# A change to a kernel

A Trainium2 kernel in Tile. Each change is traced through the code before it is run; then its result is given, and at the end why.

## The inputs

From the reference program:

~~~python
D_MODEL = 1024
BATCH = 1
SEQ = 2048
DEPTH = 1
CHUNK = 64
N_META = 16
Q_BLOCK = 128
D_MIX = D_MODEL
D_POOL = D_MIX // 2
POOL_WINDOWS = (2, 4, 8, 16)
N_POOL_GROUPS = len(POOL_WINDOWS)
POOL_GROUP = D_POOL // N_POOL_GROUPS
N_HEADS = 4
QK_NOPE = 128
QK_ROPE = 64
V_HEAD = 128
D_ATTN = N_HEADS * V_HEAD
Q_LORA = 256
KV_LORA = 128
ROPE_THETA = 10000.0
EPS = 1e-6
SPLIT_POINTS = (D_POOL, 2 * D_POOL, 2 * D_POOL + Q_LORA,
                2 * D_POOL + Q_LORA + KV_LORA,
                2 * D_POOL + Q_LORA + KV_LORA + QK_ROPE)
D_IN = 2 * D_POOL + Q_LORA + KV_LORA + QK_ROPE + D_ATTN
kernel_name = "hymba_pool_mla_hybrid"
_drawn_inputs = setup_inputs
def setup_inputs(seed: int = 0) -> dict:
    key = jax.random.key(seed)
    ks = jax.random.split(key, 16)
    f32 = jnp.float32
    def nrm(k, shape, scale):
        return jax.random.normal(k, shape, f32) * scale
    return {
        "x": nrm(ks[0], (BATCH, SEQ, D_MODEL), 1.0),
        "meta_tokens": nrm(ks[1], (N_META, D_MODEL), 1.0),
        "norm_g": 1.0 + nrm(ks[2], (DEPTH, D_MODEL), 0.02),
        "w_in": nrm(ks[3], (DEPTH, D_MODEL, D_IN), D_MODEL ** -0.5),
        "q_norm_g": 1.0 + nrm(ks[4], (DEPTH, Q_LORA), 0.02),
        "w_q_b": nrm(ks[5], (DEPTH, Q_LORA, N_HEADS * (QK_NOPE + QK_ROPE)), Q_LORA ** -0.5),
        "kv_norm_g": 1.0 + nrm(ks[6], (DEPTH, KV_LORA), 0.02),
        "w_kv_b": nrm(ks[7], (DEPTH, KV_LORA, N_HEADS * (QK_NOPE + V_HEAD)), KV_LORA ** -0.5),
        "pool_w": nrm(ks[8], (DEPTH, N_POOL_GROUPS, POOL_GROUP, POOL_GROUP), POOL_GROUP ** -0.5),
        "pool_scale": 1.0 + nrm(ks[9], (DEPTH, D_POOL), 0.02),
        "w_out": nrm(ks[10], (DEPTH, D_MIX, D_MODEL), D_MIX ** -0.5),
        "final_norm_g": 1.0 + nrm(ks[11], (D_MODEL,), 0.02),
    }
def setup_inputs(seed=0):
    import zlib
    import numpy as np
    out = dict(_drawn_inputs(seed))
    spreads = {}
    factors = {'meta_tokens': 5.875,
     'norm_g': 5.569,
     'q_norm_g': 8.0,
     'kv_norm_g': 8.0,
     'pool_scale': 8.0,
     'final_norm_g': 2.827}
    for name, (base, spread) in spreads.items():
        noise = np.random.default_rng([zlib.crc32(name.encode()), seed]).standard_normal(out[name].shape)
        drawn = base * np.exp(spread * noise) if base else spread * noise
        out[name] = __import__('jax').numpy.asarray(drawn.astype(out[name].dtype))
    for name, factor in factors.items():
        out[name] = (out[name] * factor).astype(out[name].dtype)
    return out
~~~

## The kernel

This version passes the check below.

~~~python
from contextlib import ExitStack
import numpy as np
import concourse.bass as bass
import concourse.tile as tile
from concourse import mybir
from concourse.masks import make_identity
F32 = mybir.dt.float32
F32R = mybir.dt.float32r
F16 = mybir.dt.float16
AF = mybir.ActivationFunctionType
ALU = mybir.AluOpType
AX = mybir.AxisListType
P = 128
D = 1024
SEQ = 2048
META = 16
L = SEQ + META
H = 4
CH = 64
NCH = SEQ // CH
KT = D // P
NJ = (L + P - 1) // P
G = 256
NG = SEQ // G
EPS = 1e-6
ALPHA = float(192.0 ** -0.5)
WINDOWS = (2, 4, 8, 16)
SP = float(2.0 ** 14)
SV = float(2.0 ** 8)
UNSCALE = float(2.0 ** -23)
KLO = 1024
A_ROWS = (0, 1, 1, 1, 1, 1, 1, 1, 1, 1, 1, 1, 1)
A_BUFS = (2, 2, 4)
A_LAG = (2, 0)
B1_BUFS = (2, 2, 4)
B1_LAG = (3, 1)
B2_BUFS = (2, 2, 4)
B2_LAG = (3, 1)
NS = 6
HL_PIECE = 512
QB = "m"
HOIST = 2
XAT = 1
WDVE = (10, 0, 0)
STRICT = 0
WPIECE = 256
ORDER = (5, 6, 7, 4)
QG0 = 14
QP = 3
QP2 = 15
C1W = 2
C1_AT = 12
def f(ap):
    return ap.bitcast(F32)
def hymba(tc, hT, hcat, tab, w_tok, w_m, w_out, wqT, wqr, wkT, wv, pool_w,
          gains, gkv, gfin, out):
    nc = tc.nc
    es = ExitStack()
    PSUM = bass.MemoryType.PSUM
    def open_pool(name, bufs=1, side=None, space=None):
        kw = dict(name=name, bufs=bufs)
        if not space:
            kw["reuse_waits"] = "tile"
        if side:
            kw["side"] = side
        if space:
            kw["space"] = space
        cm = tc.tile_pool(**kw)
        return cm, cm.__enter__()
    def close_pool(cm):
        cm.__exit__(None, None, None)
    ps_cm, psp = open_pool("psp", space=PSUM)
    def bank(tag, name):
        return psp.tile([P, 512], F32, name=name, tag=tag, bufs=NS if tag == "s" else 8 - NS)
    dr_cm, drp = open_pool("drp", space=bass.MemoryType.DRAM)
    const_cm, cp = open_pool("const", side="left")
    ident = cp.tile([P, P], F32, name="ident")
    make_identity(nc, ident)
    expo = cp.tile([P, 2], F32, name="expo")
    nc.gpsimd.memset(expo, -0.5)
    inv2 = cp.tile([P, 2], F32, name="inv2")
    nc.gpsimd.memset(inv2[:, 0:1], 1.0 / 256.0)
    nc.gpsimd.memset(inv2[:, 1:2], 1.0 / 128.0)
    gains_t = cp.tile([P, KT + 2 + 1 + H], F32, name="gains_t")
    nc.scalar.dma_start(out=gains_t, in_=gains)
    gin_t, gq_t, gkv_t, psc_t = gains_t[:, 0:8], gains_t[:, 8:10], gains_t[:, 10:11], gains_t[:, 11:15]
    warm = cp.tile([P, 1], F32, name="warm")
    nc.scalar.activation(out=warm, in_=expo[:, 0:1], func=AF.Exp)
    psh_t = cp.tile([P, H], F32, name="psh_t")
    nc.vector.tensor_scalar(out=psh_t, in0=psc_t, scalar1=0.5, scalar2=None, op0=ALU.mult)
    rall = cp.tile([P, 18], F32, name="rall")
    nc.gpsimd.memset(rall, 1.0)
    ca_cm, cap = open_pool("ca", side="left")
    kv_cm, kv = open_pool("kv", side="left")
    klo = kv.tile([P, 2, 2, KLO + META], F32R, name="klo")
    kx_cm, kx = open_pool("kx", side="right")
    khi = kx.tile([P, 2, 2, L - KLO], F32R, name="khi", tag="khi", bufs=1, padded_shape=[P, 2, 2, 1088])
    vh = kv.tile([P, NJ, P], F16, name="vh")
    vl = kv.tile([P, NJ, P], F16, name="vl")
    nc.gpsimd.memset(vh[:, NJ - 1, :], 0.0)
    nc.gpsimd.memset(vl[:, NJ - 1, :], 0.0)
    weh = kv.tile([P, 2, H, P], F32R, name="weh")
    wel = kv.tile([P, 2, H, P], F32R, name="wel")
    wrh = kv.tile([P, 2, G], F32R, name="wrh")
    wrl = kv.tile([P, 2, G], F32R, name="wrl")
    wvh = kv.tile([P, H, P], F32R, name="wvh")
    wvl = kv.tile([P, H, P], F32R, name="wvl")
    gqa = kv.tile([P, 2], F32, name="gqa")
    gks = kv.tile([P, 1], F32, name="gks")
    q_cm, qp = open_pool("qp", side="left")
    a_cm, ap = open_pool("ph0", side="right")
    s_cm, at = open_pool("attA", side="right")
    xb = {}
    def load_tile(j, parts=1):
        c0 = j * P
        T = min(P, L - c0)
        raw = ap.tile([P, KT, P], F32, name=f"raw{j}", tag="raw", bufs=2)
        xb[j] = (T, raw)
        kk = KT // parts
        for k in range(0, KT, kk):
            nc.sync.dma_start(out=raw[:, k:k + kk, :T], in_=hT[:, k:k + kk, c0:c0 + T])
            yield
    def load_rest(j):
        c0 = j * P
        T, raw = xb[j]
        xt = ap.tile([P, D], F32, name=f"xt{j}", tag="xt", bufs=2)
        nc.sync.dma_start(out=xt[:T], in_=hcat[c0:c0 + T, :])
        tb = ap.tile([P, 2, 64], F32, name=f"tb{j}", tag="tb", bufs=3)
        nc.sync.dma_start(out=tb[:T], in_=tab[c0:c0 + T].rearrange("t (a b) -> t a b", a=2))
        xb[j] = (T, raw, xt, tb)
    wth = ap.tile([P, KT, 448], F32R, name="wth")
    wtl = ap.tile([P, KT, 448], F32R, name="wtl")
    first = [load_tile(0, 4), load_tile(1, 4)]
    for k in range(0, KT, 2):
        wpool, wtag, wbufs = ((ap, "xt", 2), (qp, "oh", 1), (ap, "xt", 2), (qp, "ol", 1))[k // 2]
        wraw = wpool.tile([P, 2, 448], F32, name=f"wraw{k}", tag=wtag, bufs=wbufs, padded_shape=[P, 2, 512])
        if k == 0:
            nc.sync.dma_start(out=wraw[:, 0], in_=w_tok[:, 0])
            for x in first:
                next(x)
            nc.sync.dma_start(out=wraw[:, 1], in_=w_tok[:, 1])
        else:
            nc.sync.dma_start(out=wraw, in_=w_tok[:, k:k + 2])
            for x in first:
                next(x)
        for e in range(2):
            nc.scalar.mul(out=wth[:, k + e], in_=wraw[:, e], mul=gin_t[:, k + e:k + e + 1])
            nc.vector.scalar_tensor_tensor(out=wtl[:, k + e], in0=wraw[:, e], scalar=gin_t[:, k + e:k + e + 1],
                                           in1=f(wth[:, k + e]), op0=ALU.mult, op1=ALU.subtract)
    load_rest(0)
    load_rest(1)
    cq = {}
    def cq_parts(t0, n):
        parts = []
        t = max(t0, META)
        while t < t0 + n:
            r = t - META
            s = r // 512
            e = min(t0 + n, META + (s + 1) * 512)
            if s not in cq:
                cq[s] = cap.tile([P, 2, 512], F32, name=f"cq{s}", tag="ca", bufs=5)
            parts.append((s, r - s * 512, t - t0, e - t))
            t = e
        return parts
    p0 = {}
    def phase0(js):
        for j in js:
            p0[j] = (ap.tile([P, KT, P], F32R, name=f"xh{j}", tag="xh", bufs=2),
                     ap.tile([P, KT, P], F32R, name=f"xl{j}", tag="xl", bufs=2),
                     bank("s", f"tok{j}"))
        kk = 8 // len(js) // len(js)
        for k in range(0, KT, kk):
            for j in js:
                T, raw = xb[j][:2]
                xh, xl, ps = p0[j]
                nc.scalar.copy(out=xh[:, k:k + kk, :T], in_=raw[:, k:k + kk, :T])
                nc.vector.tensor_sub(out=xl[:, k:k + kk, :T], in0=raw[:, k:k + kk, :T], in1=f(xh[:, k:k + kk, :T]))
        for k in range(KT):
            for j in js:
                T = xb[j][0]
                xh, xl, ps = p0[j]
                for i, (a, w) in enumerate(((xh, wth), (xh, wtl), (xl, wth))):
                    nc.tensor.matmul(ps[:T, :448], lhsT=a[:, k, :T], rhs=w[:, k], start=k + i == 0, stop=k == KT - 1 and i == 2)
    def post0(j):
        T, raw, xt, tb = xb.pop(j)
        ps = p0.pop(j)[2]
        r = rall[:T, j:j + 1]
        ss = ap.tile([P, 1], F32, name=f"ss{j}", tag="ss", bufs=3)
        nc.scalar.activation(out=xt[:T], in_=xt[:T], func=AF.Square, accum_out=ss[:T])
        nc.gpsimd.tensor_scalar(out=ss[:T], in0=ss[:T], scalar1=1.0 / D, scalar2=EPS, op0=ALU.mult, op1=ALU.add)
        nc.gpsimd.tensor_tensor(out=r, in0=ss[:T], in1=expo[:T, 0:1], op=ALU.pow)
        s2 = ap.tile([P, 256], F32, name=f"s2{j}", tag="s2", bufs=1)
        st = ap.tile([P, 2], F32, name=f"st{j}", tag="st", bufs=3)
        nc.scalar.activation(out=s2[:T], in_=ps[:T, 0:256], func=AF.Square, scale=r, accum_out=st[:T, 0:1])
        nc.scalar.activation(out=s2[:T, :P], in_=ps[:T, 256:384], func=AF.Square, scale=r, accum_out=st[:T, 1:2])
        nc.gpsimd.tensor_tensor(out=st[:T], in0=st[:T], in1=inv2[:T], op=ALU.mult)
        nc.gpsimd.tensor_scalar(out=st[:T], in0=st[:T], scalar1=EPS, scalar2=None, op0=ALU.add)
        nc.gpsimd.tensor_tensor(out=st[:T], in0=st[:T], in1=expo[:T], op=ALU.pow)
        nc.gpsimd.tensor_scalar(out=st[:T], in0=st[:T], scalar1=r, scalar2=1.0, op0=ALU.mult, op1=ALU.mult)
        u = ap.tile([P, 512], F32, name=f"u{j}", tag="u", bufs=2)
        ra = ap.tile([P, 2, 64], F32, name=f"ra{j}", tag="ra", bufs=2)
        kr = ps[:T, 384:448]
        nc.vector.scalar_tensor_tensor(out=ra[:T, 0], in0=kr, scalar=r, in1=tb[:T, 0], op0=ALU.mult, op1=ALU.mult)
        nc.vector.scalar_tensor_tensor(out=ra[:T, 1, 0:32], in0=ps[:T, 416:448], scalar=r, in1=tb[:T, 1, 0:32], op0=ALU.mult, op1=ALU.mult)
        nc.vector.scalar_tensor_tensor(out=ra[:T, 1, 32:64], in0=ps[:T, 384:416], scalar=r, in1=tb[:T, 1, 32:64], op0=ALU.mult, op1=ALU.mult)
        nc.gpsimd.tensor_tensor(out=u[:T, 384:512].rearrange("p (a b) -> p a b", a=2),
                                in0=ra[:T, 0:1].broadcast_to([T, 2, 64]), in1=ra[:T, 1:2].broadcast_to([T, 2, 64]), op=ALU.add)
        nc.vector.tensor_scalar(out=u[:T, 0:256], in0=ps[:T, 0:256], scalar1=st[:T, 0:1], scalar2=None, op0=ALU.mult)
        nc.vector.tensor_scalar(out=u[:T, 256:384], in0=ps[:T, 256:384], scalar1=st[:T, 1:2], scalar2=None, op0=ALU.mult)
        nc.scalar.mul(out=vh[:T, j], in_=u[:T, 256:384], mul=SV)
        nc.vector.scalar_tensor_tensor(out=vl[:T, j], in0=u[:T, 256:384], scalar=SV, in1=vh[:T, j], op0=ALU.mult, op1=ALU.subtract)
        pt = bank("s", f"pt{j}").rearrange("p (a b) -> p a b", a=4)
        for a in range(4):
            nc.tensor.transpose(out=pt[:, a, :T], in_=u[:T, a * P:(a + 1) * P], identity=ident[:T, :T])
        c0 = j * P
        for (s, r0, o2, n2) in cq_parts(c0, T):
            nc.vector.tensor_copy(out=cq[s][:, :, r0:r0 + n2], in_=pt[:, 0:2, o2:o2 + n2])
        for t, b0, b1 in ((klo, 0, KLO + META), (khi, KLO, L)):
            lo, hi = max(c0, b0), min(c0 + T, b1)
            if lo < hi:
                dst, src = t[:, :, :, lo - b0:hi - b0], pt[:, 2:4, lo - c0:hi - c0]
                nc.scalar.copy(out=dst[:, 0], in_=src)
                nc.vector.tensor_sub(out=dst[:, 1], in0=src, in1=f(dst[:, 0]))
    def prep_attention():
        gk_bc = ap.tile([P, P], F32, name="gk_bc", tag="u", bufs=2, padded_shape=[P, 512])
        nc.scalar.dma_start(out=gk_bc, in_=gkv.partition_broadcast(P))
        wk_r = ap.tile([P, H, P], F32, name="wk_r", tag="u", bufs=2)
        nc.scalar.dma_start(out=wk_r, in_=wkT.rearrange("p (h c) -> p h c", h=H))
        wq_r = ap.tile([P, H, 256], F32, name="wq_r", tag="xt", bufs=2)
        nc.scalar.dma_start(out=wq_r, in_=wqT.rearrange("p (h i) -> p h i", h=H))
        wr_r = ap.tile([P, 2, 256], F32, name="wr_r", tag="raw", bufs=2, padded_shape=[P, 2, 512])
        nc.scalar.dma_start(out=wr_r, in_=wqr)
        wv_r = ap.tile([P, H, P], F32, name="wv_r", tag="raw", bufs=2, padded_shape=[P, KT, P])
        nc.scalar.dma_start(out=wv_r, in_=wv.rearrange("p (h d) -> p h d", h=H))
        nc.vector.tensor_scalar(out=gqa, in0=gq_t, scalar1=ALPHA, scalar2=None, op0=ALU.mult)
        nc.vector.tensor_scalar(out=gks, in0=gkv_t, scalar1=UNSCALE, scalar2=None, op0=ALU.mult)
        nc.vector.tensor_tensor(out=wk_r, in0=wk_r, in1=gk_bc.rearrange("p (o c) -> p o c", o=1).broadcast_to([P, H, P]), op=ALU.mult)
        for i in range(2):
            pw = bank("m", f"we{i}").rearrange("p (h c) -> p h c", h=H)
            for h in range(H):
                nc.tensor.matmul(pw[:, h], lhsT=wq_r[:, h, i * P:(i + 1) * P], rhs=wk_r[:, h], start=True, stop=True)
            nc.scalar.mul(out=weh[:, i], in_=pw, mul=gqa[:, i:i + 1])
            nc.vector.scalar_tensor_tensor(out=wel[:, i], in0=pw, scalar=gqa[:, i:i + 1], in1=f(weh[:, i]), op0=ALU.mult, op1=ALU.subtract)
            nc.scalar.mul(out=wrh[:, i], in_=wr_r[:, i], mul=gqa[:, i:i + 1])
            nc.vector.scalar_tensor_tensor(out=wrl[:, i], in0=wr_r[:, i], scalar=gqa[:, i:i + 1], in1=f(wrh[:, i]), op0=ALU.mult, op1=ALU.subtract)
        nc.scalar.mul(out=wvh, in_=wv_r, mul=gks[:, 0:1])
        nc.vector.scalar_tensor_tensor(out=wvl, in0=wv_r, scalar=gks[:, 0:1], in1=f(wvh), op0=ALU.mult, op1=ALU.subtract)
    qs = {}
    def qprep(g):
        c, o = cq[g // 2], (g % 2) * G
        ch = qp.tile([P, 2, G], F32R, name=f"ch{g}", tag="ch", bufs=1)
        cl = qp.tile([P, 2, G], F32R, name=f"cl{g}", tag="cl", bufs=1)
        nc.scalar.copy(out=ch, in_=c[:, :, o:o + G])
        nc.vector.tensor_sub(out=cl, in0=c[:, :, o:o + G], in1=f(ch))
        qh = qp.tile([P, 4, H, CH], F32R, name=f"qh{g}", tag="qh", bufs=2)
        ql = qp.tile([P, 4, H, CH], F32R, name=f"ql{g}", tag="ql", bufs=2)
        qr = qp.tile([P, 4, H, CH], F32R, name=f"qr{g}", tag="qr", bufs=2)
        for hp in range(2):
            ps = bank(QB, f"qa{g}_{hp}").rearrange("p (h c t) -> p h c t", h=2, c=4)
            for h2 in range(2):
                h = 2 * hp + h2
                i = 0
                for k in range(2):
                    for (w, x) in ((weh, ch), (wel, ch), (weh, cl)):
                        nc.tensor.matmul(ps[:, h2].rearrange("p c t -> p (c t)"), lhsT=w[:, k, h], rhs=x[:, k], start=i == 0, stop=i == 5)
                        i += 1
            dst = qh[:, :, 2 * hp:2 * hp + 2].rearrange("p c h t -> p h c t")
            nc.scalar.copy(out=dst, in_=ps)
            nc.vector.tensor_sub(out=ql[:, :, 2 * hp:2 * hp + 2].rearrange("p c h t -> p h c t"), in0=ps, in1=f(dst))
        tb = qp.tile([P, 2, 2, 64], F32, name=f"qtb{g}", tag="qtb", bufs=2)
        nc.sync.dma_start(out=tb, in_=tab[META + g * G:META + (g + 1) * G].rearrange("(s t) (a b) -> t s a b", s=2, a=2))
        ps = bank(QB, f"qp{g}")
        for s in range(2):
            i = 0
            for k in range(2):
                for (x, w) in ((ch, wrh), (ch, wrl), (cl, wrh)):
                    nc.tensor.matmul(ps[:, s * 256:(s + 1) * 256], lhsT=x[:, k, s * P:(s + 1) * P], rhs=w[:, k], start=i == 0, stop=i == 5)
                    i += 1
        p5 = ps.rearrange("p (s h d) -> p s h d", s=2, h=H)
        ra = qp.tile([P, 2, H, 64], F32, name=f"qra{g}", tag="ch", bufs=1)
        rb = qp.tile([P, 2, H, 64], F32, name=f"qrb{g}", tag="cl", bufs=1)
        for s in range(2):
            p4, cos, sin = p5[:, s], tb[:, s, 0:1], tb[:, s, 1:2]
            nc.vector.tensor_tensor(out=ra[:, s], in0=p4, in1=cos.broadcast_to([P, H, 64]), op=ALU.mult)
            nc.vector.tensor_tensor(out=rb[:, s, :, 0:32], in0=p4[:, :, 32:64], in1=sin[:, :, 0:32].broadcast_to([P, H, 32]), op=ALU.mult)
            nc.vector.tensor_tensor(out=rb[:, s, :, 32:64], in0=p4[:, :, 0:32], in1=sin[:, :, 32:64].broadcast_to([P, H, 32]), op=ALU.mult)
            nc.gpsimd.tensor_tensor(out=ra[:, s], in0=ra[:, s], in1=rb[:, s], op=ALU.add)
        pt = bank(QB, f"qt{g}").rearrange("p (s j c t) -> p s j c t", s=2, j=2, c=2)
        for s in range(2):
            for j in range(2):
                nc.tensor.transpose(out=pt[:, s, j].rearrange("p c t -> p (c t)"), in_=ra[:, s, 2 * j:2 * j + 2].rearrange("p a b -> p (a b)"), identity=ident)
        for s in range(2):
            for e in range(2):
                dst = qr[:, 2 * s:2 * s + 2, e::2].rearrange("p c h t -> p h c t")
                src = pt[e * 64:(e + 1) * 64, s]
                nc.scalar.copy(out=dst[0:64], in_=src)
                nc.vector.tensor_sub(out=dst[64:128], in0=src, in1=f(dst[0:64]))
        qs[g] = (qh, ql, qr)
    pts = {}
    seen = []
    lastq = [None]
    def scores(c, p, pool, bufs):
        qh, ql, qr = qs[c // 4]
        cc = c % 4
        n = META + CH * (c + 1)
        npad = (n + P - 1) // P * P
        nmax = META + CH * (bufs[0] + 1)
        ntm = (nmax + P - 1) // P
        blocks = []
        for t, b0, b1 in ((klo, 0, n),) if n <= KLO + META else ((klo, 0, KLO), (khi, KLO, n)):
            m = b1 - b0
            nb = (m + 511) // 512
            per = (m // 16 + nb - 1) // nb * 16
            blocks += [(o + b0, min(per, m - o), t, o) for o in range(0, m, per)]
        nb = len(blocks)
        st = qp.tile([P, 16], F32, name=f"st{c}_{p}", tag="st", bufs=6)
        mx, sm = st[:, 0:nb], st[:, 5:5 + nb]
        nm, tot, rs, ri = st[:, 10:11], st[:, 11:12], st[:, 12:13], st[:, 13:14]
        def q(t, rows=P):
            return t[:rows, cc, 2 * p:2 * p + 2].rearrange("p h t -> p (h t)")
        pss = []
        for bi, (o, w, kt, ko) in enumerate(blocks):
            ps = bank("s", f"s{c}_{p}_{bi}")
            sl = slice(ko, ko + w)
            nc.tensor.matmul(ps[:, :w], lhsT=q(qh), rhs=kt[:, 0, 0, sl], start=True, stop=False)
            nc.tensor.matmul(ps[:, :w], lhsT=q(qh), rhs=kt[:, 1, 0, sl], start=False, stop=False)
            nc.tensor.matmul(ps[:, :w], lhsT=q(ql), rhs=kt[:, 0, 0, sl], start=False, stop=False)
            nc.tensor.matmul(ps[:, :w], lhsT=q(qr), rhs=kt[:, 0, 1, sl], start=False, stop=False)
            lastq[0] = nc.tensor.matmul(ps[:, :w], lhsT=q(qr, 64), rhs=kt[:64, 1, 1, sl], start=False, stop=True)
            if nb > 1:
                nc.vector.reduce_max(out=mx[:, bi:bi + 1], in_=ps[:, :w], axis=AX.X)
            else:
                nc.vector.reduce_max(out=nm, in_=ps[:, :w], axis=AX.X, negate=True)
            pss.append(ps)
        if nb > 1:
            nc.vector.reduce_max(out=nm, in_=mx, axis=AX.X, negate=True)
        def get_pt():
            return pool.tile([P, 2 * npad // P, P], F16, name=f"pt{c}_{p}", tag="pt", bufs=bufs[3], padded_shape=[P, 2 * ntm, P])
        def get_hl():
            return pool.tile([P, 2 * npad], F16, name=f"hl{c}_{p}", tag="hl", bufs=bufs[2], padded_shape=[P, 2 * ntm * P])
        pre = None
        if pool not in seen:
            seen.append(pool)
            pre = (get_pt(), get_hl())
        pr = pool.tile([P, n], F32, name=f"p{c}_{p}", tag="p", bufs=bufs[1], padded_shape=[P, nmax])
        for bi, (o, w, _, _) in enumerate(blocks):
            nc.scalar.activation(out=pr[:, o:o + w], in_=pss[bi][:, :w], func=AF.Exp, bias=nm, accum_out=sm[:, bi:bi + 1])
        if nb > 1:
            nc.vector.reduce_sum(out=tot, in_=sm, axis=AX.X)
        else:
            tot = sm
        nc.vector.reciprocal(out=ri, in_=tot)
        nc.vector.tensor_scalar(out=rs, in0=ri, scalar1=SP, scalar2=None, op0=ALU.mult)
        def finish():
            hf = pre[1] if pre else get_hl()
            hl = hf.rearrange("p (a n) -> p a n", a=2)
            if npad > n:
                nc.gpsimd.memset(hl[:, :, n:], 0.0)
            np_ = max(1, round(n / HL_PIECE))
            step_ = (n // 16 + np_ - 1) // np_ * 16
            for o in range(0, n, step_):
                e = min(n, o + step_)
                nc.gpsimd.tensor_scalar(out=hl[:, 0, o:e], in0=pr[:, o:e], scalar1=ri, scalar2=SP, op0=ALU.mult, op1=ALU.mult)
                nc.vector.scalar_tensor_tensor(out=hl[:, 1, o:e], in0=pr[:, o:e], scalar=rs, in1=hl[:, 0, o:e], op0=ALU.mult, op1=ALU.subtract)
            pt = pre[0] if pre else get_pt()
            nc.sync.dma_start_transpose(out=pt, in_=hf)
            pts[(c, p)] = (pt, npad // P)
        return finish
    og = {}
    attn = {}
    def pv(c, p):
        g = c // 4
        if g not in og:
            og[g] = [qp.tile([P, H, 4, CH], F32R, name=f"oh{g}", tag="oh", bufs=1),
                     qp.tile([P, H, 4, CH], F32R, name=f"ol{g}", tag="ol", bufs=1), 0]
        oh, ol, _ = og[g]
        ps = bank("m", f"o{c}_{p}")
        pt, nt = pts.pop((c, p))
        i = 0
        for t in range(nt):
            for (v, a) in ((vh, 0), (vh, nt), (vl, 0)):
                nc.tensor.matmul(ps[:, :P], lhsT=v[:, t], rhs=pt[:, a + t], start=i == 0, stop=i == 3 * nt - 1)
                i += 1
        src = ps[:, :P].rearrange("p (h t) -> p h t", h=2)
        hs = slice(2 * p, 2 * p + 2)
        nc.scalar.copy(out=oh[:, hs, c % 4], in_=src)
        nc.vector.tensor_sub(out=ol[:, hs, c % 4], in0=src, in1=f(oh[:, hs, c % 4]))
        og[g][2] += 1
        if og[g][2] == 8:
            vproj(g)
    cab = []
    def vproj(g):
        oh, ol, _ = og.pop(g)
        pool = cab[0] if g >= 5 else cap
        t = pool.tile([P, H, G], F32, name=f"at{g}", tag="ca", bufs=3 if g >= 5 else 5)
        for hp in range(2):
            ps = bank("m", f"av{g}_{hp}")
            for h2 in range(2):
                h = 2 * hp + h2
                for i, (w, x) in enumerate(((wvh, oh), (wvl, oh), (wvh, ol))):
                    nc.tensor.matmul(ps[:, h2 * G:(h2 + 1) * G], lhsT=w[:, h], rhs=x[:, h].rearrange("p c t -> p (c t)"), start=i == 0, stop=i == 2)
            nc.scalar.copy(out=t[:, 2 * hp:2 * hp + 2].rearrange("p h t -> p (h t)"), in_=ps)
        attn[g] = t
    pend = []
    fin = []
    def step(c, p, pool, bufs, lag, delay):
        fin.append(scores(c, p, pool, bufs))
        while len(fin) > delay:
            fin.pop(0)()
        pend.append((c, p))
        while len(pend) > lag:
            if STRICT:
                with tc.issue_after(lastq[0].ins):
                    pv(*pend.pop(0))
            else:
                pv(*pend.pop(0))
    def flush():
        while fin:
            fin.pop(0)()
        while pend:
            pv(*pend.pop(0))
    SUBS = [(0, 272)] + [(272 + 256 * i, 256) for i in range(7)]
    MORDER = (0, 4, 1, 5, 2, 6, 3, 7, 8, 9, 10, 11)
    PASSES = ((0,), (1, 2, 3), (4, 5, 6, 7))
    cpools = []
    cnt = {"x": 0, "wr": 0, "wh": 0, "wl": 0}
    xs, wts, mixg, rbcs = {}, {}, {}, {}
    def wtile(tag, cols, dt, name):
        n = cnt[tag]
        cnt[tag] += 1
        pool = cpools[0 if len(cpools) == 1 or n % 4 < 2 else 1]
        return pool.tile([P, cols], dt, name=name, tag=tag, bufs=2, padded_shape=[P, 1088 if tag == "wr" else D])
    def xtile(name):
        n = cnt["x"]
        cnt["x"] += 1
        if n % 4 == 0:
            t = kx.tile([P, 2, 2176], F32R, name=name, tag="khi", bufs=1)[:, :, :2048 + (128 if n == 0 else 0)]
        else:
            t = cpools[1].tile([P, 2, 2048], F32R, name=name, tag=f"y{n % 4}", bufs=1)
        return t[:, 0], t[:, 1]
    def load_x(i):
        o, n = SUBS[i]
        h_, l_ = xtile(f"y{i}")
        xh = h_[:, :KT * n].rearrange("p (k t) -> p k t", k=KT)
        xl = l_[:, :KT * n].rearrange("p (k t) -> p k t", k=KT)
        for k0 in (0, 4):
            raw = wtile("wr", 4 * n, F32, f"yr{i}_{k0}").rearrange("p (k t) -> p k t", k=4)
            nc.sync.dma_start(out=raw, in_=hT[:, k0:k0 + 4, o:o + n])
            for k in range(k0, k0 + 4):
                nc.scalar.mul(out=xh[:, k], in_=raw[:, k - k0], mul=gin_t[:, k:k + 1])
                nc.vector.scalar_tensor_tensor(out=xl[:, k], in0=raw[:, k - k0], scalar=gin_t[:, k:k + 1], in1=f(xh[:, k]),
                                               op0=ALU.mult, op1=ALU.subtract)
        xs[i] = (xh, xl)
        pool, b = (cpools[0], 1) if i == 0 else (cpools[1], 4)
        rbcs[i] = pool.tile([P, n], F32, name=f"rbc{i}", tag="rbc", bufs=b)
        nc.scalar.dma_start(out=rbcs[i], in_=rd[o:o + n].partition_broadcast(P))
    def load_w(ps_, m):
        wr = wtile("wr", D, F32, f"wr{ps_}_{m}")
        nc.sync.dma_start(out=wr, in_=w_m[m])
        wh = wtile("wh", D, F32R, f"wh{ps_}_{m}")
        wl = wtile("wl", D, F32R, f"wl{ps_}_{m}")
        for n, o in enumerate(range(0, D, WPIECE)):
            sl = slice(o, o + WPIECE)
            nc.scalar.copy(out=wh[:, sl], in_=wr[:, sl])
            eng = nc.vector if WDVE[ps_] >> n & 1 else nc.gpsimd
            eng.tensor_tensor(out=wl[:, sl], in0=wr[:, sl], in1=f(wh[:, sl]), op=ALU.subtract)
        wts[(ps_, m)] = (wh.rearrange("p (k c) -> p k c", k=KT), wl.rearrange("p (k c) -> p k c", k=KT))
    def mproj(ps_, m, i):
        o, n = SUBS[i]
        sk = n - G if m >= 4 else 0
        wh, wl = wts[(ps_, m)]
        xh, xl = xs[i]
        ps = bank("s", f"mp{i}_{m}")
        e = 0
        for k in range(KT):
            for (a, x) in ((wh, xh), (wl, xh), (wh, xl)):
                nc.tensor.matmul(ps[:, :n - sk], lhsT=a[:, k], rhs=x[:, k, sk:n], start=e == 0, stop=e == 3 * KT - 1)
                e += 1
        return ps
    def pool_in(g, i, ps):
        n = SUBS[i][1]
        c1, carry = cw["pool"], cw["carry"]
        u = c1.tile([P, 16 + n], F32, name=f"u{i}_{g}", tag="u", bufs=2, padded_shape=[P, 288])
        nc.gpsimd.tensor_copy(out=u[:, 0:16], in_=carry[:, g])
        nc.vector.tensor_tensor(out=u[:, 16:16 + n], in0=ps[:, :n], in1=rbcs[i], op=ALU.mult)
        nc.gpsimd.tensor_copy(out=carry[:, g], in_=u[:, n:n + 16])
        src, lo, stp = u, 0, 1
        for q in range(g + 1):
            lo += stp
            dst = c1.tile([P, 16 + n], F32, name=f"w{i}_{g}_{q}", tag="win", bufs=2, padded_shape=[P, 288])
            nc.vector.tensor_add(out=dst[:, lo:16 + n], in0=src[:, lo:16 + n], in1=src[:, lo - stp:16 + n - stp])
            src = dst
            stp *= 2
        t0 = 16 + n - G
        pl = c1.tile([P, G], F32, name=f"pl{i}_{g}", tag="th", bufs=2)
        nc.vector.scalar_tensor_tensor(out=pl, in0=src[:, t0:16 + n], scalar=1.0 / WINDOWS[g], in1=u[:, t0:16 + n],
                                       op0=ALU.mult, op1=ALU.subtract)
        plh = c1.tile([P, G], F32R, name=f"plh{i}_{g}", tag="plh", bufs=2)
        pll = c1.tile([P, G], F32R, name=f"pll{i}_{g}", tag="pll", bufs=1)
        nc.scalar.copy(out=plh, in_=pl)
        nc.vector.tensor_sub(out=pll, in0=pl, in1=f(plh))
        return plh, pll
    def gate(m, i, ps):
        n = SUBS[i][1]
        gt = cw["pool"].tile([P, G], F32, name=f"gt{i}_{m}", tag="gt", bufs=3)
        th = cw["pool"].tile([P, G], F32, name=f"th{i}_{m}", tag="th", bufs=2)
        nc.vector.tensor_tensor(out=gt, in0=ps[:, :G], in1=rbcs[i][:, n - G:n], op=ALU.mult)
        nc.scalar.activation(out=th, in_=gt, func=AF.Tanh, scale=0.5)
        nc.vector.scalar_tensor_tensor(out=gt, in0=th, scalar=1.0, in1=gt, op0=ALU.add, op1=ALU.mult)
        return gt
    def pool_out(g, i, plh, pll, gt):
        pwh, pwl = cw["pw"]
        ps = bank("m", f"pm{i}_{g}")
        for e, (w, x) in enumerate(((pwh, plh), (pwl, plh), (pwh, pll))):
            nc.tensor.matmul(ps[:, :G], lhsT=w[:, g], rhs=x, start=e == 0, stop=e == 2)
        nc.vector.scalar_tensor_tensor(out=mixg[i][:, g], in0=ps[:, :G], scalar=psh_t[:, g:g + 1],
                                       in1=gt, op0=ALU.mult, op1=ALU.mult)
    cw = {}
    def pre_c(pool):
        cpools.append(pool)
        cw["pool"] = pool
        cw["carry"] = pool.tile([P, H, 16], F32, name="carry")
        nc.gpsimd.memset(cw["carry"], 0.0)
        mixg[0] = pool.tile([P, H, G], F32, name="mix0")
        load_x(0)
        load_w(0, MORDER[0])
        load_w(0, MORDER[1])
        pw_r = wtile("wr", H * P, F32, "pw_r")
        nc.sync.dma_start(out=pw_r, in_=pool_w)
        pwh = pool.tile([P, H, P], F32R, name="pwh")
        pwl = pool.tile([P, H, P], F32R, name="pwl")
        pw4 = pw_r.rearrange("p (g d) -> p g d", g=H)
        nc.scalar.copy(out=pwh, in_=pw4)
        nc.vector.tensor_sub(out=pwl, in0=pw4, in1=f(pwh))
        cw["pw"] = (pwh, pwl)
    wos = {}
    def load_wo(kp):
        woh, wol = (t.rearrange("p (k n) -> p k n", k=2) for t in xtile(f"wo{kp}"))
        for e in range(2):
            k = 2 * kp + e
            wr = wtile("wr", D, F32, f"wor{k}")
            nc.sync.dma_start(out=wr, in_=w_out[:, k])
            nc.scalar.copy(out=woh[:, e], in_=wr)
            nc.vector.tensor_sub(out=wol[:, e], in0=wr, in1=f(woh[:, e]))
            wos[k] = (woh[:, e], wol[:, e])
    delayed = []
    def run_pass(ps_):
        subs = PASSES[ps_]
        for pi in range(0, len(MORDER), 2):
            m0, m1 = MORDER[pi], MORDER[pi + 1]
            for n, i in enumerate(subs):
                if i not in xs:
                    load_x(i)
                for m in (m0, m1):
                    if (ps_, m) not in wts:
                        load_w(ps_, m)
                if n == len(subs) // 2 and pi + 2 < len(MORDER):
                    load_w(ps_, MORDER[pi + 2])
                    load_w(ps_, MORDER[pi + 3])
                q0 = mproj(ps_, m0, i)
                if m0 < 4:
                    pls = pool_in(m0, i, q0)
                else:
                    g0 = gate(m0, i, q0)
                g1 = gate(m1, i, mproj(ps_, m1, i))
                while delayed:
                    pool_out(*delayed.pop())
                if m0 < 4:
                    delayed.append((m0, i, *pls, g1))
                else:
                    t = attn[i]
                    for m, gt in ((m0, g0), (m1, g1)):
                        nc.gpsimd.tensor_tensor(out=t[:, m - 8], in0=t[:, m - 8], in1=gt, op=ALU.mult)
                if ps_ == 0 and XAT <= pi // 2 < XAT + 3:
                    load_x(1 + pi // 2 - XAT)
                if ps_ == 0 and pi == len(MORDER) - 2:
                    load_w(1, MORDER[0])
                    load_w(1, MORDER[1])
                if pi == len(MORDER) - 2:
                    if ps_ == 2:
                        load_wo(n)
                    elif ps_ == 1:
                        if n == 0:
                            load_x(4)
                            load_w(2, MORDER[0])
                            load_w(2, MORDER[1])
                        load_x(5 + n)
            del wts[(ps_, m0)], wts[(ps_, m1)]
    rows = [(c, p) for c in range(8) for p in range(2)]
    per_tile = {j: v for j, v in zip(range(4, 17), A_ROWS)}
    phase0((0, 1))
    for j in range(2, NJ):
        for _ in load_tile(j):
            pass
        phase0((j,))
        post0(j - 2)
        load_rest(j)
        if j == 2:
            prep_attention()
        if j == QG0:
            qprep(ORDER[0])
        if j == NJ - 1:
            post0(j - 1)
            post0(j)
        if j == 4:
            qprep(0)
        if j == 7:
            qprep(1)
        for _ in range(per_tile.get(j, 0)):
            step(*rows.pop(0), at, (7,) + A_BUFS, *A_LAG)
    while rows:
        step(*rows.pop(0), at, (7,) + A_BUFS, *A_LAG)
    pr0 = tc.cur_priority
    flush()
    rt = ap.tile([18, P], F32, name="rt", tag="u", bufs=2, padded_shape=[18, 512])
    prt = bank("m", "prt")
    nc.tensor.transpose(out=prt[:18, :P], in_=rall, identity=ident)
    nc.scalar.copy(out=rt, in_=prt[:18, :P])
    rd = drp.tile([18 * P], F32, name="rd")
    nc.scalar.dma_start(out=rd.rearrange("(a b) -> a b", b=P), in_=rt)
    close_pool(s_cm)
    close_pool(a_cm)
    cb_cm, cbp = open_pool("cab", side="right")
    cab.append(cbp)
    s_cm, at = open_pool("attB", side="right")
    order = ORDER
    for gi, g in enumerate(order):
        for c in range(4 * g + 3, 4 * g - 1, -1):
            if c % 4 == QP:
                qprep(order[gi + 1] if gi + 1 < 4 else 3)
            for p in range(2):
                if gi == 0 and c % 4 == 3 and p < HOIST:
                    with tc.high_priority(offset=tc.cur_priority - pr0):
                        step(c, p, at, (NCH - 1,) + B1_BUFS, *B1_LAG)
                else:
                    step(c, p, at, (NCH - 1,) + B1_BUFS, *B1_LAG)
    if QP2 == 15:
        qprep(2)
    for p in range(2):
        step(15, p, at, (NCH - 1,) + B1_BUFS, *B1_LAG)
    flush()
    close_pool(s_cm)
    c1_cm, c1 = open_pool("c1", side="right")
    s_cm, at = open_pool("attC", side="right")
    for c in range(14, 7, -1):
        if c == QP2:
            qprep(2)
        for p in range(2):
            step(c, p, at, (14,) + B2_BUFS, *B2_LAG)
        if c == C1_AT:
            pre_c(c1)
    flush()
    close_pool(s_cm)
    close_pool(q_cm)
    close_pool(kv_cm)
    mx_cm, mxp = open_pool("mixp", side="left")
    for i in range(1, NG):
        mixg[i] = mxp.tile([P, H, G], F32, name=f"mix{i}")
    gf = mxp.tile([P, D], F32, name="gf")
    c2_cm, c2 = open_pool("c2", side="right")
    cpools.append(c2)
    run_pass(0)
    run_pass(1)
    run_pass(2)
    nc.scalar.dma_start(out=gf, in_=gfin.partition_broadcast(P))
    for t in range(SEQ // P):
        xr = wtile("wr", D, F32, f"xr{t}")
        nc.sync.dma_start(out=xr, in_=hcat[META + t * P:META + (t + 1) * P, :])
        mh = wtile("wh", D, F32R, f"mh{t}").rearrange("p (k t) -> p k t", k=KT)
        ml = wtile("wl", D, F32R, f"ml{t}").rearrange("p (k t) -> p k t", k=KT)
        a = attn[t // 2][:, :, (t % 2) * P:(t % 2 + 1) * P]
        m = mixg[t // 2][:, :, (t % 2) * P:(t % 2 + 1) * P]
        nc.scalar.copy(out=mh[:, 0:4], in_=m)
        nc.scalar.copy(out=mh[:, 4:8], in_=a)
        nc.gpsimd.tensor_tensor(out=ml[:, 0:4], in0=m, in1=f(mh[:, 0:4]), op=ALU.subtract)
        nc.vector.tensor_sub(out=ml[:, 4:8], in0=a, in1=f(mh[:, 4:8]))
        ss = c2.tile([P, 4], F32, name=f"oss{t}", tag="oss", bufs=3)
        for hf in range(2):
            ps = bank("s", f"op{t}_{hf}")
            sl = slice(hf * 512, hf * 512 + 512)
            i = 0
            for k in range(KT):
                wh, wl = wos[k]
                for (x, w) in ((mh, wh), (mh, wl), (ml, wh)):
                    nc.tensor.matmul(ps, lhsT=x[:, k], rhs=w[:, sl], start=i == 0, stop=i == 3 * KT - 1)
                    i += 1
            nc.vector.tensor_add(out=xr[:, sl], in0=ps, in1=xr[:, sl])
            sq = mxp.tile([P, 512], F32, name=f"osq{t}_{hf}", tag="osq", bufs=1)
            nc.scalar.activation(out=sq, in_=xr[:, sl], func=AF.Square, accum_out=ss[:, hf:hf + 1])
        nc.gpsimd.tensor_tensor(out=ss[:, 2:3], in0=ss[:, 0:1], in1=ss[:, 1:2], op=ALU.add)
        nc.gpsimd.tensor_scalar(out=ss[:, 2:3], in0=ss[:, 2:3], scalar1=1.0 / D, scalar2=EPS, op0=ALU.mult, op1=ALU.add)
        nc.gpsimd.tensor_tensor(out=ss[:, 3:4], in0=ss[:, 2:3], in1=expo[:, 0:1], op=ALU.pow)
        nc.vector.scalar_tensor_tensor(out=xr, in0=xr, scalar=ss[:, 3:4], in1=gf, op0=ALU.mult, op1=ALU.mult)
        nc.sync.dma_start(out=out[t * P:(t + 1) * P, :], in_=xr)
    close_pool(c2_cm)
    close_pool(c1_cm)
    close_pool(cb_cm)
    close_pool(kx_cm)
    close_pool(mx_cm)
    close_pool(ca_cm)
    close_pool(const_cm)
    close_pool(dr_cm)
    close_pool(ps_cm)
def rope_constants():
    a = np.arange(32, dtype=np.float32) / np.float32(32)
    inv = np.float32(1.0) / (10000.0 ** a.astype(np.float64)).astype(np.float32)
    ang = (np.arange(L, dtype=np.float32)[:, None] * inv[None, :]).astype(np.float64)
    c, s = np.cos(ang).astype(np.float32), np.sin(ang).astype(np.float32)
    return np.ascontiguousarray(np.concatenate([c, c, -s, s], axis=1))
def layout(x, meta_tokens, norm_g, w_in, q_norm_g, w_q_b, kv_norm_g, w_kv_b,
           pool_w, pool_scale, w_out, final_norm_g):
    A = lambda v: np.ascontiguousarray(np.asarray(v))
    x, meta_tokens = A(x), A(meta_tokens)
    hcat = A(np.concatenate([meta_tokens, x[0]], axis=0))
    w_in = A(w_in)[0]
    wq = A(w_q_b)[0].reshape(256, H, 192)
    wkv = A(w_kv_b)[0].reshape(128, H, 256)
    wm = np.concatenate([w_in[:, :1024], w_in[:, 1472:1984]], axis=1)
    return {
        "hT": A(hcat.T.reshape(KT, P, L).transpose(1, 0, 2)),
        "hcat": hcat,
        "tab": rope_constants(),
        "w_tok": A(w_in[:, 1024:1472].reshape(KT, P, 448).transpose(1, 0, 2)),
        "w_m": A(wm.reshape(KT, P, 12, P).transpose(2, 1, 0, 3).reshape(12, P, D)),
        "w_out": A(A(w_out)[0].reshape(KT, P, D).transpose(1, 0, 2)),
        "wqT": A(wq[:, :, :128].transpose(2, 1, 0).reshape(P, H * 256)),
        "wqr": A(wq[:, :, 128:].reshape(2, P, 256).transpose(1, 0, 2)),
        "wkT": A(wkv[:, :, :128].transpose(2, 1, 0).reshape(P, H * P)),
        "wv": A(wkv[:, :, 128:].reshape(P, H * P)),
        "pool_w": A(A(pool_w)[0].transpose(1, 0, 2).reshape(P, H * P)),
        "gains": A(np.concatenate([A(norm_g)[0].reshape(KT, P).T, A(q_norm_g)[0].reshape(2, P).T,
                                   A(kv_norm_g)[0].reshape(1, P).T, A(pool_scale)[0].reshape(H, P).T], axis=1)),
        "gkv": A(A(kv_norm_g)[0]),
        "gfin": A(final_norm_g),
    }
def kernel(x, meta_tokens, norm_g, w_in, q_norm_g, w_q_b, kv_norm_g, w_kv_b,
           pool_w, pool_scale, w_out, final_norm_g):
    import concourse.bacc as bacc
    from concourse.bass_utils import run_bass_kernel_spmd
    arrays = layout(x, meta_tokens, norm_g, w_in, q_norm_g, w_q_b, kv_norm_g, w_kv_b,
                    pool_w, pool_scale, w_out, final_norm_g)
    nc = bacc.Bacc("TRN2", target_bir_lowering=False, num_devices=1)
    args = [nc.dram_tensor(f"{k}_in", v.shape, mybir.dt.from_np(v.dtype), kind="ExternalInput").ap()
            for k, v in arrays.items()]
    out = nc.dram_tensor("out_dram", (SEQ, D), F32, kind="ExternalOutput").ap()
    with tile.TileContext(nc, schedule_with_timeline_sim=True) as tc:
        hymba(tc, *args, out)
    r = run_bass_kernel_spmd(nc, [{f"{k}_in": v for k, v in arrays.items()}], core_ids=[0])
    return r.results[0]["out_dram"].reshape(1, SEQ, D)
~~~

## The check

Each version is built for the chip and then run in the instruction-level simulator with its race detector on. The run must end, and the outputs must be finite and agree with the reference within bounds. A version can fail by a data race, a semaphore race, a deadlock, NaN or inf, wrong values, a read of memory that it has not written, or a refusal by the build. The simulator fills memory that was never written with NaN and refuses most reads of bytes that still belong to an earlier tile. Tile gives a tile its slot at its first write; tiles of one tag take their slots in the order in which the code first writes them, while other ready work may be reordered; a deadlock over slots is found when the kernel is built. The race detector takes semaphore waits and drains, with what follows from them, as order. Queue order serves between TensorE's matmuls and transposes, except in the row-tile case below; on another engine it does not order a compute instruction's write after an earlier compute instruction's read, whatever the distance. It also counts as data races, when nothing orders them, two engines on one PSUM bank and 32-partition quadrant, reads included; two matmuls from different row tiles of one tiling mode into one bank and quadrant; and two Pool instructions in which different Q7 cores both read or both write the same 16 partitions, the cores being counted from each operand's start partition. A wait on an engine's compute instruction covers its earlier compute instructions. Most reads of SBUF or PSUM bytes last written under another tensor's name are refused, padding included.

## Change 1, to the kernel above

~~~diff
--- before.py
+++ after.py
@@ -25,10 +25,12 @@
 EPS = 1e-6
 ALPHA = float(192.0 ** -0.5)
 WINDOWS = (2, 4, 8, 16)
-SP = float(2.0 ** 14)
 SV = float(2.0 ** 8)
-UNSCALE = float(2.0 ** -23)
+UNSCALE = float(2.0 ** -9)
+LNP = float(14.0 * np.log(2.0))
+LPOOL = (0, 1, 0, 1, 0)
 KLO = 1024
+PRE = ("th", "th", "pht")
 A_ROWS = (0, 1, 1, 1, 1, 1, 1, 1, 1, 1, 1, 1, 1)
 A_BUFS = (2, 2, 4)
 A_LAG = (2, 0)
@@ -37,7 +39,6 @@
 B2_BUFS = (2, 2, 4)
 B2_LAG = (3, 1)
 NS = 6
-HL_PIECE = 512
 QB = "m"
 HOIST = 2
 XAT = 1
@@ -297,6 +298,19 @@
                 nc.vector.tensor_sub(out=dst[64:128], in0=src, in1=f(dst[0:64]))
         qs[g] = (qh, ql, qr)
     pts = {}
+    rsum = {}
+    rbs = {}
+    def recips(g):
+        rs = rsum.pop(g)[0]
+        ri = qp.tile([P, 8], F32, name=f"ri{g}", tag="ri", bufs=2)
+        nc.vector.reciprocal(out=ri, in_=rs.rearrange("p c a -> p (c a)"))
+        ps = bank("m", f"rt{g}")
+        nc.tensor.transpose(out=ps[:8, :P], in_=ri, identity=ident)
+        rt = qp.tile([8, P], F32, name=f"rt{g}", tag="rt", bufs=1)
+        nc.scalar.copy(out=rt, in_=ps[:8, :P])
+        rd_ = drp.tile([8, 2, CH], F32, name=f"rd{g}")
+        nc.scalar.dma_start(out=rd_.rearrange("a h t -> a (h t)"), in_=rt)
+        rbs[g] = rd_
     seen = []
     lastq = [None]
     def scores(c, p, pool, bufs):
@@ -315,7 +329,11 @@
         nb = len(blocks)
         st = qp.tile([P, 16], F32, name=f"st{c}_{p}", tag="st", bufs=6)
         mx, sm = st[:, 0:nb], st[:, 5:5 + nb]
-        nm, tot, rs, ri = st[:, 10:11], st[:, 11:12], st[:, 12:13], st[:, 13:14]
+        nm, nb_ = st[:, 10:11], st[:, 11:12]
+        g = c // 4
+        if g not in rsum:
+            rsum[g] = [qp.tile([P, 4, 2], F32, name=f"rs{g}", tag="rs", bufs=2), 0]
+        tot = rsum[g][0][:, cc, p:p + 1]
         def q(t, rows=P):
             return t[:rows, cc, 2 * p:2 * p + 2].rearrange("p h t -> p (h t)")
         pss = []
@@ -338,31 +356,35 @@
             return pool.tile([P, 2 * npad // P, P], F16, name=f"pt{c}_{p}", tag="pt", bufs=bufs[3], padded_shape=[P, 2 * ntm, P])
         def get_hl():
             return pool.tile([P, 2 * npad], F16, name=f"hl{c}_{p}", tag="hl", bufs=bufs[2], padded_shape=[P, 2 * ntm * P])
-        pre = None
+        def get_p():
+            return pool.tile([P, n], F32, name=f"p{c}_{p}", tag="p", bufs=bufs[1], padded_shape=[P, nmax])
+        pre = {}
         if pool not in seen:
             seen.append(pool)
-            pre = (get_pt(), get_hl())
-        pr = pool.tile([P, n], F32, name=f"p{c}_{p}", tag="p", bufs=bufs[1], padded_shape=[P, nmax])
+            for ch in PRE[len(seen) - 1]:
+                pre[ch] = {"t": get_pt, "h": get_hl, "p": get_p}[ch]()
+        nc.vector.tensor_scalar(out=nb_, in0=nm, scalar1=LNP, scalar2=None, op0=ALU.add)
+        pr = pre["p"] if "p" in pre else get_p()
+        hf = pre["h"] if "h" in pre else get_hl()
+        hl = hf.rearrange("p (a n) -> p a n", a=2)
+        if npad > n:
+            nc.gpsimd.memset(hl[:, :, n:], 0.0)
         for bi, (o, w, _, _) in enumerate(blocks):
-            nc.scalar.activation(out=pr[:, o:o + w], in_=pss[bi][:, :w], func=AF.Exp, bias=nm, accum_out=sm[:, bi:bi + 1])
+            sl = slice(o, o + w)
+            nc.scalar.activation(out=pr[:, sl], in_=pss[bi][:, :w], func=AF.Exp, bias=nb_,
+                                 accum_out=sm[:, bi:bi + 1] if nb > 1 else tot)
         if nb > 1:
             nc.vector.reduce_sum(out=tot, in_=sm, axis=AX.X)
-        else:
-            tot = sm
-        nc.vector.reciprocal(out=ri, in_=tot)
-        nc.vector.tensor_scalar(out=rs, in0=ri, scalar1=SP, scalar2=None, op0=ALU.mult)
+        for bi, (o, w, _, _) in enumerate(blocks):
+            sl = slice(o, o + w)
+            nc.scalar.copy(out=hl[:, 0, sl], in_=pr[:, sl])
+            eng = nc.gpsimd if LPOOL[bi] else nc.vector
+            eng.tensor_tensor(out=hl[:, 1, sl], in0=pr[:, sl], in1=hl[:, 0, sl], op=ALU.subtract)
+        rsum[g][1] += 1
+        if rsum[g][1] == 8:
+            recips(g)
         def finish():
-            hf = pre[1] if pre else get_hl()
-            hl = hf.rearrange("p (a n) -> p a n", a=2)
-            if npad > n:
-                nc.gpsimd.memset(hl[:, :, n:], 0.0)
-            np_ = max(1, round(n / HL_PIECE))
-            step_ = (n // 16 + np_ - 1) // np_ * 16
-            for o in range(0, n, step_):
-                e = min(n, o + step_)
-                nc.gpsimd.tensor_scalar(out=hl[:, 0, o:e], in0=pr[:, o:e], scalar1=ri, scalar2=SP, op0=ALU.mult, op1=ALU.mult)
-                nc.vector.scalar_tensor_tensor(out=hl[:, 1, o:e], in0=pr[:, o:e], scalar=rs, in1=hl[:, 0, o:e], op0=ALU.mult, op1=ALU.subtract)
-            pt = pre[0] if pre else get_pt()
+            pt = pre["t"] if "t" in pre else get_pt()
             nc.sync.dma_start_transpose(out=pt, in_=hf)
             pts[(c, p)] = (pt, npad // P)
         return finish
@@ -393,13 +415,19 @@
         oh, ol, _ = og.pop(g)
         pool = cab[0] if g >= 5 else cap
         t = pool.tile([P, H, G], F32, name=f"at{g}", tag="ca", bufs=3 if g >= 5 else 5)
+        rd_ = rbs.pop(g).rearrange("(c a) h t -> a h c t", a=2)
+        rb = [qp.tile([P, 2, 4, CH], F32, name=f"rb{g}_{p}", tag=("ch", "cl")[p], bufs=1) for p in range(2)]
+        for p in range(2):
+            for h in range(2):
+                nc.scalar.dma_start(out=rb[p][:, h], in_=rd_[p, h].partition_broadcast(P))
         for hp in range(2):
             ps = bank("m", f"av{g}_{hp}")
             for h2 in range(2):
                 h = 2 * hp + h2
                 for i, (w, x) in enumerate(((wvh, oh), (wvl, oh), (wvh, ol))):
                     nc.tensor.matmul(ps[:, h2 * G:(h2 + 1) * G], lhsT=w[:, h], rhs=x[:, h].rearrange("p c t -> p (c t)"), start=i == 0, stop=i == 2)
-            nc.scalar.copy(out=t[:, 2 * hp:2 * hp + 2].rearrange("p h t -> p (h t)"), in_=ps)
+            nc.vector.tensor_tensor(out=t[:, 2 * hp:2 * hp + 2].rearrange("p h t -> p (h t)"), in0=ps,
+                                    in1=rb[hp].rearrange("p h c t -> p (h c t)"), op=ALU.mult)
         attn[g] = t
     pend = []
     fin = []
~~~

### Trace

1. The hunks in order.
 - Constants: `SP` and `HL_PIECE` go, `UNSCALE` becomes 2^-9, and `LNP`, `LPOOL` and `PRE` are new.
 - `recips(g)` is new: tags `ri` (2), `rt` (1), a bank `m`, and a DRAM tile `rd{g}` in `drp`.
 - `scores`: `nb_` is st column 11; `tot` is a column of the new `rs` tile (tag `rs`, 2).
 - `scores` body: `hl` is now allocated, padded and filled here, piece by score block; `finish` keeps only the transpose.
 - `vproj`: two `rb` tiles under tags `ch` and `cl`, four ACT DMAs, and a VectorE multiply in place of the ScalarE copy.

2. Scale: does the algebra still hold? Before, p carried 2^14/sum and v carried 2^8, so 2^-23 left 1/2, which the gate `(tanh+1)*x` needs. Now p carries e^LNP = 2^14, and `accum_out` sums those scaled values, so tot = 2^14·sum. PV gives 2^22·sum·o, the multiply by 1/tot gives 2^8·o, and 2^-9 leaves 1/2. Rounding in `nb_` multiplies numerator and sum alike. The factor agrees.

3. fp16 range: `nm` is minus the row maximum, so pr peaks near 2^14 = 16384, under 65504. The residue pr − hi is at most a few units. tot is at least about 16384, so the reciprocal is finite. No inf arises.

4. Block coverage of `hl`. For c=0, n=80, npad=128, there is one block [0,80) and the memset fills [80,128) of both halves. For c=7, n=528, nb=2, per=272: [0,272) and [272,528). For c=31, n=2064: klo gives 512+512, and khi has m=1040, nb=3, per=352: 352, 352, 336; five blocks in all. `LPOOL` has five entries, `mx` uses 0:5, `sm` 5:10, `nm` 10 and `nb_` 11. Every byte the transpose reads is written under `hl`.

5. Is `rs` complete before the reciprocal? With nb=1 the Exp writes `tot` through `accum_out`; with nb>1 `reduce_sum(out=tot)` does. `rsum[g][1]` reaches 8 only after four c and two p. The orders are c 0..7, then 23..20, 27..24, 31..28, 19..16, then 15, 14..8; each group's eight are consecutive. `rsum.pop(g)` comes after the last, so no column is missing.

6. Layout of the reciprocals. Score partitions are (h t), h of 2, t of 64, and `ri` columns are (c a). The transpose puts row 2c+a, column 64h+t into `ps[:8, :P]`, an fp32 [128,8] against `ident`, like `prt`. DRAM is [8,2,64]; the rearranged `rd_[p, h]` is [4,64] over c and t, broadcast to [128,4,64] into `rb[p][:, h]`. In `vproj`, ps column is h2·256+64c+t for head 2hp+h2, and `rb[hp]` flattened is the same. Heads and tokens match.

7. Legality. The multiply has one PSUM input and one SBUF input, fp32 out to SBUF. The Trainium skill's PSUM page allows VectorE at most one tensor from PSUM. `eng.tensor_tensor` on Pool reads only pr and hl, both SBUF. DMAs touch SBUF and DRAM only. All start at partition 0, so neither quadrants nor Q7 core offsets differ.

8. Does moving `hl` into `scores` starve its 2 slots? With delay 1 (phases B): scores(0) takes slot 0, scores(1) slot 1, then finish(0) transposes hl0; scores(2) needs slot 0, whose release was written earlier. In phase A, delay 0, finish follows at once. Tag `p` is released by the subtracts in the same call. pt keeps 4 slots with lag 3. The hoisted steps 23,0 and 23,1 take `hl` slots 0 and 1 of attB without waiting on later code.

9. Tags `ch`/`cl`, one slot each. `qprep` writes ch, then qra after the last matmul on ch; rb follows qra's transposes. rb is released by the vproj multiplies; the next qprep waits on those. `vproj(5)` falls inside group 6, after `qprep(7)` at c=27, so the chain only points backwards. rb bytes are 2·4·64·4=2048, equal to ch.

10. Could `rt`, `m` and `rd{g}` close a ring? recips(g) precedes vproj(g) by the pv lag: two steps in phase A, three later. Its bank is released by the ScalarE copy; `rt` by its store. av banks wait on rb, which waits on the DRAM store, all earlier in code. Even were all `rd_` tiles to share one slot, vproj(g) precedes recips of the next group, five or more steps on. No ring.

11. Are the DRAM write and read ordered? Both are ACT DMAs, and the Trainium skill's DMA page says the same queue does not order two DMAs; only a completion wait does. Both go through the tile `rd{g}` from `drp`, and Tile inserts the wait, as it does for pool tiles. The region through `rearrange` is a view of the same tile.

12. Space, in bytes per partition. qp: 8192+4096+24576+2048+384 = 39296, plus rs 64, ri 64, rt 512 = 39936. const 680, ca 20480, kv 41740: left total 102836. Phase A: kx 17408, ph0 69156, attA 19584 gives 208984. Phase B: 17408+12288+68736 gives 201268. Phase C: 17408 + cab 12288 + attC 32384 + c1 47424 (wr 8704, wh/wl 16384, mix0 4096, carry 256, rbc 1088, pw 4096, u/win 4608, th/plh/pll 5120, gt 3072) gives 212340. The SBUF page's 224−16 KiB is 212992. Rounding the tiny tiles to 32 bytes adds about 172: 212512. It fits by some hundreds of bytes, which is thin.

13. `PRE`: three pools reach `seen` (A, B, C), indices 0 to 2, every letter in the dict. `pre["t"]` is consumed in that step's finish. Removed names `SP`, `HL_PIECE` have no remaining readers. The tile name `rt{g}` is used in both PSUM and SBUF, in separate pools; no printed line makes that a fault.

14. Removed waits: finish's Pool scale and its waits on `ri` go with their operands. The transpose now waits on ScalarE, VectorE and Pool writers of `hl`, all under Tile's tracking.

15. Forecast: no fault found. The riskiest new access is the DRAM round trip of the reciprocals, closed by `rd_ = drp.tile(...)` tracked as a tile. The residual risk is phase C's space, summed to fit by some hundreds of bytes, so the version is expected to pass.

Verdict before the run: it passes the check (chance of passing: 80 in 100).

### Result

The version passed the check.

## Why change 1 passed

A near version deadlocked:

~~~text
DeadlockException: Deadlock detected!
Tile qtb7_2760 (needed by I-2761, InstDMACopy from kernel.py::271) is waiting for a slot of tag 'qtb' of pool 'qp' (bufs=2); all of that tag's slots are held by qtb5_1533, qtb6_2137.
Tile ch5_1496 (needed by I-1498, InstTensorCopy from kernel.py::253) is waiting for a slot of tag 'ch' of pool 'qp' (bufs=1); all of that tag's slots are held by rb0_0_1317.
Tile hl6_1_1909 (needed by I-1910, InstMemset from kernel.py::371) is waiting for a slot of tag 'hl' of pool 'attA' (bufs=2); all of that tag's slots are held by hl5_1_1848, hl6_0_1877.
[cut]
~~~

From that version to this one (the hunks that bear on the fault; 3 others are left out):

~~~diff
--- before.py
+++ after.py
@@ -310,9 +311,5 @@
         rd_ = drp.tile([8, 2, CH], F32, name=f"rd{g}")
         nc.scalar.dma_start(out=rd_.rearrange("a h t -> a (h t)"), in_=rt)
-        rb = [qp.tile([P, 2, 4, CH], F32, name=f"rb{g}_{p}", tag=("ch", "cl")[p], bufs=1) for p in range(2)]
-        for p in range(2):
-            for h in range(2):
-                nc.scalar.dma_start(out=rb[p][:, h], in_=rd_.rearrange("(c a) h t -> a h c t", a=2)[p, h].partition_broadcast(P))
-        rbs[g] = rb
+        rbs[g] = rd_
     seen = []
     lastq = [None]
@@ -416,4 +416,9 @@
         pool = cab[0] if g >= 5 else cap
         t = pool.tile([P, H, G], F32, name=f"at{g}", tag="ca", bufs=3 if g >= 5 else 5)
+        rd_ = rbs.pop(g).rearrange("(c a) h t -> a h c t", a=2)
+        rb = [qp.tile([P, 2, 4, CH], F32, name=f"rb{g}_{p}", tag=("ch", "cl")[p], bufs=1) for p in range(2)]
+        for p in range(2):
+            for h in range(2):
+                nc.scalar.dma_start(out=rb[p][:, h], in_=rd_[p, h].partition_broadcast(P))
         for hp in range(2):
             ps = bank("m", f"av{g}_{hp}")
@@ -423,5 +428,5 @@
                     nc.tensor.matmul(ps[:, h2 * G:(h2 + 1) * G], lhsT=w[:, h], rhs=x[:, h].rearrange("p c t -> p (c t)"), start=i == 0, stop=i == 2)
             nc.vector.tensor_tensor(out=t[:, 2 * hp:2 * hp + 2].rearrange("p h t -> p (h t)"), in0=ps,
-                                    in1=rbs[g][hp].rearrange("p h c t -> p (h c t)"), op=ALU.mult)
+                                    in1=rb[hp].rearrange("p h c t -> p (h c t)"), op=ALU.mult)
         attn[g] = t
     pend = []
~~~

The place most likely to break is `rb`, which borrows the one-slot tags `ch` and `cl` from `qprep`. Here it is made in `vproj`, just before the multiplies that are its only readers, so its slot is free again when `vproj` ends.

The near version made `rb` in `recips(g)`, called from `scores`. With `A_ROWS`, row (3,1) runs at j=12 and wrote `rb0`. With `A_LAG` 2, `pv(3,1)` and so `vproj(0)` come with row (4,1) at j=14, after `qprep(ORDER[0])`, that is `qprep(5)`, at the same j. Hence the message: `ch5` waits for a slot "held by rb0_0". The other half of the ring is likely the tag `m`: the banks of `qprep(5)` need `ch5`, and `o3_1` comes after them in first-write order, so `vproj(0)` cannot run. The waits of `qtb7` and `hl6_1` are likely consequences.

In this version `rb0` is first written after `qprep(5)`, so for its slots it waits only for `qra5` and `qrb5`, written earlier. The deciding rule, that tiles of one tag are first written in code order, comes from the stated check; the held slot comes from the message. Three other hunks differ and are not printed here; they are said not to bear on the fault.

On a chip. No chip run of this version is shown, and a pass in the simulator leaves that open.

The trace in hindsight. The forecast was right. Step 9 decided it: `rb` comes after `qprep` and is released inside `vproj`. It worked the case of `vproj(5)`; group 0, where the near version stuck, obeys the same order, and step 9 did not follow the `m` banks.

Step 10 is false in "by the pv lag: two steps in phase A, three later": `flush()` cuts this to no further step for groups 1 and 2 and two steps for group 4. Its conclusion stands.

The byte sums of step 12 recount correctly, phase C to 212340. The pass settles that doubt about space, and, for the simulator only, the DRAM round trip that step 15 ranked riskiest. The shared-slot case for `rd_` in step 10 was a hypothesis.

To carry over. When a new tile borrows a one-slot tag, check in code order that its last reader is written before the tag's next tile, counting the lag between producer and consumer, and follow other shared tags such as the PSUM banks that could close the ring.
